# A change to a kernel

A Trainium2 kernel in raw Bass. Each change is traced through the code before it is run; then its result is given, and at the end why.

## The inputs

From the reference program:

~~~python
D_MODEL = 1024
BATCH = 1
SEQ = 256
DEPTH = 1
N_MEM = 256
EPS = 1e-6
NEG = -1e30
A_HEADS = 16
A_HEAD_DIM = 64
A_WIDTH = A_HEADS * A_HEAD_DIM
MOBA_BLOCK = 256
MOBA_TOPK = 3
MOBA_Q_CHUNK = 32
ROPE_THETA = 10000.0
B_HEADS = 8
B_KEY_DIM = 128
B_VAL_DIM = D_MODEL // B_HEADS
B_KEY_WIDTH = B_HEADS * B_KEY_DIM
B_VAL_WIDTH = B_HEADS * B_VAL_DIM
HGRN_CHUNK = 64
X_HEADS = 4
X_HEAD_DIM = D_MODEL // X_HEADS
FFN_HIDDEN = ((8 * D_MODEL + 3 * 256 - 1) // (3 * 256)) * 256
IN_WIDTHS = (A_WIDTH, A_WIDTH, A_WIDTH, B_KEY_WIDTH, B_KEY_WIDTH, B_VAL_WIDTH, B_VAL_WIDTH, D_MODEL, D_MODEL)
IN_WIDTH = A_WIDTH * 3 + B_KEY_WIDTH * 2 + B_VAL_WIDTH * 2 + D_MODEL * 2
DEPTH_2 = 2
N_MIXERS = 4
HEAD_DIM = 64
Q_BLOCK = 128
D_FF = 2816
NEG_2 = -1e30
FORCE = 1e9
NSA_HQ = 16
NSA_HKV = 4
CMP_BLOCK = 32
CMP_STRIDE = 16
CMP_HIDDEN = 256
SEL_BLOCK = 64
SEL_TOPK = 16
NSA_WINDOW = 512
NSA_IN = NSA_HQ * HEAD_DIM + 6 * NSA_HKV * HEAD_DIM + 3 * NSA_HQ
DIFF_H = 8
GDN_H = 8
def setup_inputs(seed=0):
    out = dict(first_inputs(seed))
    for name, value in second_inputs(seed + 1).items():
        if name != "x":
            out[name + "_2"] = value
    return out
def setup_inputs(seed=0):
    import zlib
    import numpy as np
    out = dict(_drawn_inputs(seed))
    spreads = {}
    factors = {'norm_mix_g': 3.833,
     'hgrn_norm_g': 5.602,
     'norm_x_g': 8.0,
     'norm_mem_g': 8.0,
     'norm_ffn_g': 2.885,
     'ffn1_norm_2': 4.095,
     'mix_norm_2': 2.791,
     'ffn2_norm_2': 5.061,
     'nsa_q_norm_2': 8.0,
     'nsa_k_norm_2': 8.0,
     'nsa_cmp_pos_2': 7.91,
     'diff_q_norm_2': 5.183,
     'diff_k_norm_2': 6.27,
     'diff_subln_2': 6.478}
    for name, (base, spread) in spreads.items():
        noise = np.random.default_rng([zlib.crc32(name.encode()), seed]).standard_normal(out[name].shape)
        drawn = base * np.exp(spread * noise) if base else spread * noise
        out[name] = __import__('jax').numpy.asarray(drawn.astype(out[name].dtype))
    for name, factor in factors.items():
        out[name] = (out[name] * factor).astype(out[name].dtype)
    return out
~~~

## The kernel

This version passes the check below. Parts that the changes do not touch are left out, as marked.

~~~python
import math
from contextlib import ExitStack
import numpy as np
import concourse.bass as bass
from concourse import mybir
D = 1024
S = 256
FF = 2816
EPS = 1e-6
NEG = -1e30
LAM_INIT = 0.8 - 0.6 * math.exp(-0.3 * 1)
PCOLS = {}
def _pcols():
    at = 0
# ... lines 15 to 24 left out
CCOLS = {}
def _ccols():
    at = 0
# ... lines 28 to 35 left out
NSLOPE = [float(np.float32(2.0) ** np.float32(-8.0 * (i + 1) / 16)) for i in range(16)]
DSLOPE = [float(np.float32(2.0) ** np.float32(-8.0 * (i + 1) / 8)) for i in range(8)]
HALVES = (64, 32, 16, 8, 4, 2, 1)
# ... lines 39 to 41 left out
        at, n = CCOLS[name]
# ... lines 43 to 48 left out
    dist = np.concatenate([p[:, None] - p[None, :], 128 + p[:, None] - np.arange(256)[None, :]], 1)
# ... lines 50 to 60 left out
    bias = np.where(dc >= 0, -sl * dc, NEG).reshape(128, 480)
# ... lines 62 to 69 left out
        self.sem, self.step, self.n, self.at = sem, step, 0, {}
    def tick(self, key):
        self.n += self.step
        self.at[key] = self.n
        return self.sem
# ... lines 75 to 77 left out
    def wait_ge(self, signal, key):
        value = signal.at.get(key, 0) if self.counting else signal.at[key]
        if self.seen.get(signal.sem, 0) < value:
            self.seen[signal.sem] = value
            self.e.wait_ge(signal.sem, value)
# ... lines 83 to 90 left out
    def add(name, ids, src=None):
        for i in ids:
            units.append(((name, i), A[src or name][i], 2048, False))
    def ffn(w_in, w_out):
        for c in range(11):
            add(w_in, (c, 11 + c))
        for i in range(16):
            units.append(((w_out, i), A[w_out][i], 1408, False))
# ... lines 99 to 109 left out
    for half in range(2):
# ... lines 111 to 114 left out
    for half in range(2):
# ... lines 116 to 124 left out
def program(nc, A, out):
# ... lines 126 to 132 left out
    add, sub, mult, amax = ALU.add, ALU.subtract, ALU.mult, ALU.max
# ... lines 134 to 143 left out
    with ctx:
        def sb(name, shape, dt=f32):
            return ctx.enter_context(nc.sbuf_tensor(name, shape, dt))
        def signal(name, step=1):
            s = Signal(ctx.enter_context(nc.semaphore("s_" + name)), step)
            SIGNALS.append(s)
            return s
# ... lines 151 to 156 left out
        HT = sb("HT", [128, 8, S])
# ... lines 158 to 162 left out
        TMP = sb("TMP", [128, 3, 512])
        STAT = sb("STAT", [128, 768])
# ... lines 165 to 172 left out
        FB = sb("FB", [128, NB * 2048 + 1024 + 2048])
# ... lines 174 to 180 stand in the diff
        SQ, RS, T2 = TMP[:, 0, :], TMP[:, 1, :], TMP[:, 2, :]
        raw = [signal(f"raw{i}", 16) for i in range(NRAW)]
        small = {n: signal("in_" + n, 16) for n in ("x0", "x1", "w0", "x", "con", "par", "pos", "msk", "mem", "cc", "w2", "lam")}
# ... lines 184 to 187 left out
        ssq = signal("ssq")
# ... lines 189 to 192 left out
        hgrn_o = signal("hgrn_o")
# ... lines 194 to 204 left out
        gated = signal("gated")
# ... lines 206 to 211 stand in the diff
        silu = signal("silu")
# ... lines 213 to 216 left out
        parts = signal("parts")
        rscaled = signal("rscaled")
        cols = signal("cols")
        hrow = signal("hrow")
        lb_done = signal("lb")
        msk_done = signal("mskd")
        table_v = signal("table_v")
        fg_done = signal("fgd")
        scan = signal("scan")
# ... lines 226 to 231 stand in the diff
        scaled = signal("scaled")
        maxed = signal("maxed")
        recip = signal("recip")
# ... lines 235 to 240 left out
        normed = signal("normed")
# ... lines 242 to 254 stand in the diff
        stat_of = {}
        stat_at = [0]
        def stat(name, n):
            if name not in stat_of:
                stat_of[name] = stat_at[0]
                stat_at[0] += n
                assert stat_at[0] <= 768, "STAT"
            return STAT[:, stat_of[name]:stat_of[name] + n]
        def F(i):
            if i == 0:
                return F0
            return FA[:, (i - 1) * 2048:i * 2048] if i <= NA else FB[:, (i - 1 - NA) * 2048:(i - NA) * 2048]
        def tiles(ap, t):
            return ap.rearrange("p (k t) -> p k t", t=t)
        def bc(ap, n, axis):
            u = ap.unsqueeze(axis)
            shape = list(u.shape)
            shape[axis] = n
            return u.to_broadcast(shape)
        def par(name, i=None):
            at, n = PCOLS[name]
            return PAR[:, at:at + n] if i is None else PAR[:, at + i:at + i + 1]
        def con(name):
            at, n = CCOLS[name]
            return CON[:, at:at + n]
        def half(buf, n):
            return buf[:, n * 512:n * 512 + 512]
# ... lines 282 to 286 left out
        ident, ones64, ones128 = con("ident"), con("ones64"), con("ones128")
        eps = con("eps")
        QA, KA, VA, GA, BT, KB, IB, OG, QB = [F(i) for i in range(1, 10)]
        OA, GB = QA, HT[:, :, :].rearrange("p k t -> p (k t)")
        OB, MB, MEM = QB, OG, IB
# ... lines 292 to 305 stand in the diff
        kd = [tiles(F(2)[:, n * 1024:n * 1024 + 1024], 256) for n in range(2)]
# ... lines 307 to 314 left out
        PC = F(7).rearrange("p (j h n) -> p j h n", j=2, h=32)[:, :, 0:16, :]
# ... lines 316 to 322 left out
        DIAGS = {"nsa": [F(4)[:, n * 256:n * 256 + 256] for n in range(8)],
                 "diff": [F(7)[:, n * 256:n * 256 + 256] for n in range(8)]}
        def slot(name, i):
# ... lines 326 to 331 stand in the diff
        gv = gates.rearrange("p (j h c) -> p j h c", j=2, c=3)
# ... lines 333 to 339 left out
        def pt_former(name, i):
            at = {"moba": i, "nsa": 16 + i, "diff": 48 + i // 2}[name] - 3
            if at < 0:
                return None
# ... lines 344 to 350 stand in the diff
            r = RN[stage][:, 0:256]
# ... lines 352 to 354 left out
        def tensor(e, counting):
# ... lines 356 to 368 left out
            def mm(o, l, r, start=True, stop=True):
                return e.matmul(o, l, r, start=start, stop=stop)
# ... lines 371 to 420 left out
            def norm_sum(stage):
# ... lines 422 to 433 stand in the diff
                x = two(XN[stage])
# ... lines 435 to 450 left out
            def scores(name, i, qh, kh, ready):
                b = take("aux", (name, "s", i))
                for s, k in ready:
                    q.wait_ge(s, k)
                mm(b[:, 0:128], qh(0), kh[:, 0:128])
                mm(b[:, 128:384], qh(1), kh).then_inc(scored.tick((name, i)), 1)
                empties((name, "s", i), (scaled, (name, i)))
# ... lines 458 to 498 left out
            def chunk(r):
                at = {"b": 1, "qb": 3, "qa": 5, "ka": 7, "og": 13, "ga": 19, "gb": 21}
                ids = {"b": 16, "qb": 12, "qa": 0, "ka": 4, "og": 24, "ga": 28, "gb": 32}
                for g, r0 in at.items():
                    if r0 <= r < r0 + 2:
                        for n in (2 * (r - r0), 2 * (r - r0) + 1):
                            if (g, n) == ("b", 0):
                                first_unit()
                                norm_sum("mix")
                            elif g in ("qa", "ka"):
                                unit_T(("w_in", ids[g] + n), xT, "mix", 8, (swapped, (g, n, 3)), (cosd, (g, n)))
                            else:
                                unit_T(("w_in", ids[g] + n), xT, "mix", 8, (rscaled, (g, n)))
                for name, c0, r0 in (("va", 4, 9), ("ib", 10, 11)):
                    if r0 <= r < r0 + 2:
                        c = r - r0
                        proj_N("w_in", c0 + c, xT, "mix", 8, lambda j: (copied, (name, c, j)))
            def moba(i):
                if 0 <= i < 16:
                    scores("moba", i, lambda j: head(QA, i)[:, j * 128:j * 128 + 128], head(KA, i), [(roped, ("ka", 3))])
                if 0 <= i - 2 < 16:
                    turn_over("moba", i - 2)
                h = i - 3
                if 0 <= h < 16:
                    if h % 2 == 0:
                        take("open", ("moba", "o", h // 2))
                        empties(("moba", "o", h // 2), (pair, ("moba", h // 2)))
                    rows = h % 2 * 64
                    for c in range(2):
                        q.wait_ge(copied, ("va", c, 1))
                    weigh("moba", h, in_bank(("moba", "o", h // 2))[rows:rows + 64, 0:256],
                          lambda s: tiles(VA, D)[:, s, h * 64:h * 64 + 64])
            def products(lv, lhs, rhs):
                for g in range(4):
                    b = take("aux", ("level", lv, g))
                    for n in range(4):
                        at = (4 * g + n) * 128
# ... lines 536 to 538 left out
            def hgrn(i):
                if i == 0:
                    q.wait_ge(kb_done, 3)
                    q.wait_ge(qb_done, 3)
                    products(7, KB, QB)
# ... lines 544 to 555 stand in the diff
                        for n in range(4):
                            t = mm(b[:, n * 128:n * 128 + 128], o3[:, 4 * g + n, 0, :], o3[:, 4 * g + n, 1, :])
                        t.then_inc(leveled.tick(("rest", g)), 1)
# ... lines 559 to 784 left out
                    weigh("diff", i - 5, b[:, h % 2 * 256:h % 2 * 256 + 256], lambda s: tiles(VD, D)[:, s, h * 128:h * 128 + 128])
# ... lines 786 to 789 left out
        def scalar(e, counting):
# ... lines 791 to 805 left out
            def norm_hi(stage, k, src):
                q.wait_ge(small["par"], 0)
                e.activation(two(XN[stage])[0][:, k, :], src, ACT.Copy, scale=gain(stage, k)).then_inc(xhi.tick((stage, k)), 1)
# ... lines 809 to 814 stand in the diff
                q.wait_ge(small["con"], 0)
                q.wait_ge(ssq, stage)
# ... lines 817 to 862 left out
            def ffn(stage, w_in, w_out, after):
# ... lines 864 to 875 left out
                for m in range(8):
                    asked((w_out, 2 * m))
                    asked((w_out, 2 * m + 1))
                    if after:
                        chunk_hi(after, m)
# ... lines 881 to 888 stand in the diff
                if pt_former(name, i) is not None:
                    q.wait_ge(weighed, pt_former(name, i))
                e.activation(PT[:, pt_slot(name, i), :], in_bank((name, "t", i))[:, 0:384], ACT.Copy).then_inc(
# ... lines 892 to 897 left out
            q.wait_ge(small["w0"], 0)
            e.activation(WH[:, 0, 0:1024], RAW[:, 0, 0:1024], ACT.Copy).then_inc(hi_done.tick("first half"), 1)
            q.wait_ge(raw[0], 0)
# ... lines 901 to 906 stand in the diff
                e.activation(x, x, ACT.Exp).then_inc(lb_exp.tick(n), 1)
            def first(g, n):
# ... lines 909 to 919 left out
                if g in ("qa", "ka"):
# ... lines 921 to 928 left out
                    for c in range(4):
                        src = in_bank(("w_in", i))[(c ^ 1) * 32:(c ^ 1) * 32 + 32, :]
                        e.activation(TMP[c * 32:c * 32 + 32, n % 2, :], src, ACT.Copy).then_inc(swapped.tick((g, n, c)), 1)
            def second(g, n):
# ... lines 933 to 938 stand in the diff
# ... lines 939 to 946 left out
            def chunk(r):
# ... lines 948 to 965 left out
                for name, c0, r0, buf in (("va", 4, 9, VA), ("ib", 10, 11, IB)):
                    if r0 <= r < r0 + 2:
                        c = r - r0
                        rows_copy("w_in", c0 + c, (name, c), lambda j: tiles(buf, D)[:, j, c * 512:c * 512 + 512], "mix")
# ... lines 970 to 975 stand in the diff
                QK = (GA, GB)[lv % 2]
                q.wait_ge(level_v, (lv, "d"))
                q.wait_ge(level_v, (lv, "e"))
                e.activation(QK, QK, ACT.Exp).then_inc(decay.tick(lv), 1)
            def hgrn(i):
                if i == 1:
                    prepare(0)
                if 2 <= i < 8:
                    prepare(i - 1)
                if i == 8:
                    b3, o3 = [z.rearrange("p (h b c) -> p h b c", h=8, b=2) for z in (BT, GB)]
                    q.wait_ge(leveled, (5, 3))
                    q.wait_ge(scan, (3, 3))
                    e.activation(o3[:, :, 1, :], b3[:, :, 1, :], ACT.Exp).then_inc(decay.tick(("rest", 1)), 1)
                    q.wait_ge(level_v, ("rest", "e"))
                    e.activation(o3[:, :, 0, :], o3[:, :, 0, :], ACT.Exp).then_inc(decay.tick(("rest", 0)), 1)
                if i == 9:
                    for g in range(2):
                        q.wait_ge(leveled, ("rest", g))
                        q.wait_ge(zeroed, "sh")
                        copy(("rest", g), SHb[:, 4 * g:4 * g + 4, 1, :], tiles(in_bank(("rest", g))[:, :], 128))
# ... lines 997 to 1018 left out
                        high_part(("ob", h), tiles(OB, 256)[:, h, :], XS, h * 256, 256)
# ... lines 1020 to 1027 left out
            for j in range(8):
                asked(("w_br_hgrn", j) if j < 4 else ("wkv_x", j - 4))
                if j < 4:
                    if j == 0:
                        q.wait_ge(small["mem"], 0)
# ... lines 1033 to 1038 stand in the diff
                if j == 4:
# ... lines 1040 to 1054 left out
            def cross_exp(h):
                st, b = stat(("x", h), 4), in_bank(("xs", h))
                q.wait_ge(xmax, (h, 1))
# ... lines 1058 to 1069 stand in the diff
                if h == 2:
# ... lines 1071 to 1198 left out
        def vector(e, counting):
# ... lines 1200 to 1213 left out
            def norm_lo(stage, k, src):
# ... lines 1215 to 1220 stand in the diff
                e.tensor_tensor(tiles(dst, 256), tiles(in_bank(UNITS[u][0])[:, :], 256), r_of(stage), mult).then_inc(rscaled.tick(key), 1)
# ... lines 1222 to 1227 stand in the diff
                h = HT[:, k, :]
                if factor == 1.0:
                    e.tensor_tensor(h, h, src, add).then_inc(hrow.tick((stage, k)), 1)
                else:
                    e.scalar_tensor_tensor(h, src, factor, h, mult, add).then_inc(hrow.tick((stage, k)), 1)
            def out_units(stage, name, before, after):
                for n in range(4):
                    asked((name, n))
                    for m in range(2):
                        k = 2 * n + m
                        q.wait_ge(*((used, U[(name, n)]) if m else (half0, (name, n))))
# ... lines 1239 to 1246 stand in the diff
                    q.wait_ge(rstd, "final2")
                    e.tensor_tensor(R1[:, 0:256], R1[:, 0:256], in_bank(("norm", stage))[:, 256:512], mult).then_inc(cols.tick("final"), 1)
# ... lines 1249 to 1260 left out
                        e.scalar_tensor_tensor(HT[:, c, :], HT[:, c, :], par("final_g", c), RR, mult, mult).then_inc(hrow.tick(("final", c)), 1)
# ... lines 1262 to 1266 left out
                for m in range(8):
                    asked((w_out, 2 * m))
                    asked((w_out, 2 * m + 1))
# ... lines 1270 to 1287 stand in the diff
                e.reciprocal(r, r).then_inc(recip.tick((name, i)), 1)
                q.wait_ge(recip, (name, i))
# ... lines 1290 to 1304 left out
            e.tensor_tensor(WL[:, 0, 0:1024], RAW[:, 0, 0:1024], WH[:, 0, 0:1024].bitcast(f32), sub).then_inc(lo_done.tick("first half"), 1)
            q.wait_ge(hi_done, 0)
            e.tensor_tensor(WL[:, 0, 1024:2048], RAW[:, 0, 1024:2048], WH[:, 0, 1024:2048].bitcast(f32), sub).then_inc(lo_done.tick(0), 1)
# ... lines 1308 to 1314 stand in the diff
            q.wait_ge(lb_done, "max")
            e.tensor_tensor(l0, par("lb0"), lb, sub).then_inc(lb_done.tick(0), 1)
            e.tensor_tensor(l1, par("lb1"), lb, sub).then_inc(lb_done.tick(1), 1)
            q.wait_ge(lb_exp, 1)
            e.tensor_tensor(l1, l0, l1, add).then_inc(lb_done.tick("sum"), 1)
# ... lines 1320 to 1354 left out
                    e.tensor_tensor(z, z, r_of("mix", 1), mult).then_inc(table_v.tick(("r", n)), 1)
# ... lines 1356 to 1371 left out
            def second(g, n):
                if g == "b":
# ... lines 1374 to 1381 left out
                    for m in range(4):
                        oo = o[:, m * 128:m * 128 + 128]
                        e.tensor_tensor_scan(oo, con("one"), oo, 0.0, mult, add).then_inc(scan.tick((n, m)), 1)
                if g == "qb":
                    o = half(QB, n)
# ... lines 1387 to 1393 stand in the diff
# ... lines 1394 to 1406 left out
            def chunk(r):
                for g, r0, i in GROUPS:
                    if r == r0 and g == "qa":
                        tables()
                    if r0 <= r < r0 + 2:
                        for n in (2 * (r - r0), 2 * (r - r0) + 1):
                            asked(("w_in", i + n))
                            follow((g, n))
                if r in (9, 15):
                    follow()
                    follow()
                for c0, r0 in ((4, 9), (10, 11)):
                    if r0 <= r < r0 + 2:
                        for n in range(2):
                            asked(("w_in", 2 * (c0 + r - r0) + n))
# ... lines 1422 to 1428 stand in the diff
                if 0 <= h < 16 and h % 2 == 1:
                    q.wait_ge(weighed, ("moba", h))
                    e.tensor_copy(tiles(OA, 256)[:, h // 2, :], in_bank(("moba", "o", h // 2))[:, 0:256]).then_inc(pair.tick(("moba", h // 2)), 1)
# ... lines 1432 to 1439 left out
            def prepare(lv):
                hs, QK = HALVES[lv], (GA, GB)[lv % 2]
                v = "p (g two s) -> p g two s"
                q4, b4, o4 = [z.rearrange(v, two=2, s=hs) for z in (QB, BT, QK)]
                bm = b4[:, :, 0, hs - 1:hs].to_broadcast([128, 1024 // hs, hs])
                q.wait_ge(scan, (3, 3))
                q.wait_ge(qb_done, 3)
                if lv >= 2:
                    q.wait_ge(leveled, (lv - 2, 3))
# ... lines 1449 to 1461 stand in the diff
# ... lines 1462 to 1465 left out
                if i == 8:
                    b3, o3, q3 = [z.rearrange("p (h b c) -> p h b c", h=8, b=2) for z in (BT, GB, QB)]
                    end = b3[:, :, 0, 127:128].to_broadcast([128, 8, 128])
                    q.wait_ge(leveled, (5, 3))
# ... lines 1470 to 1475 stand in the diff
                    q.wait_ge(level_v, ("rest", "q"))
                    for g in range(4):
                        q.wait_ge(hgrn_o, g)
                        e.tensor_copy(half(OB, g), in_bank(("ob", g))[:, :]).then_inc(ob_done.tick(g), 1)
                if i in (11, 12):
                    for g in (2 * i - 22, 2 * i - 21):
                        ob = half(OB, g)
# ... lines 1483 to 1492 left out
                        low_part(("ob", h), tiles(OB, 256)[:, h, :], XS, h * 256, 256)
# ... lines 1494 to 1503 left out
            for j in range(8):
                asked(("w_br_hgrn", j) if j < 4 else ("wkv_x", j - 4))
# ... lines 1506 to 1511 stand in the diff
                    scale(("kx", j - 5), U[("wkv_x", j - 5)], half(KX, j - 5), "mem")
# ... lines 1513 to 1540 left out
            def cross_recip(h):
                st = stat(("x", h), 4)
                q.wait_ge(expd, ("x", h, 1))
                e.reciprocal(st[:, 2:4], st[:, 2:4]).then_inc(recip.tick(("x", h)), 1)
# ... lines 1545 to 1551 left out
# ... lines 1552 to 1559 stand in the diff
# ... lines 1560 to 1629 left out
            e.tensor_scalar(ncol, RN["mix_0"][:, 256:260:2], -1.0, None, mult).then_inc(cols.tick("ncol"), 1)
# ... lines 1631 to 1671 left out
            e.tensor_tensor(s3, s3, bc(mx, 15, 2), sub).then_inc(cmp_v.tick("sub"), 1)
            for i in range(39):
                if i == 1:
                    q.wait_ge(cmp_act, "sc")
                    e.tensor_reduce(mx, s3, X, add).then_inc(cmp_v.tick("sum"), 1)
# ... lines 1677 to 1684 left out
                    q.wait_ge(zeroed, "pc")
                    for j in range(2):
# ... lines 1687 to 1695 stand in the diff
                    settle("nsa", i - 1, gv[:, :, h, 1 + n])
# ... lines 1697 to 1710 left out
            e.tensor_tensor(lam4[:, 2:3], lam4[:, 1:2], lam4[:, 0:1], sub).then_inc(lam_v.tick("diff"), 1)
# ... lines 1712 to 1725 left out
            for n in range(8, 12):
# ... lines 1727 to 1735 stand in the diff
# ... lines 1736 to 1741 left out
            out_units("diff", "diff_w_out", "ffn1_1", "ffn2_1")
# ... lines 1743 to 1873 stand in the diff
                e.dma_start(GB[:, n * 1024:n * 1024 + 1024], A["x"][:, n * 1024:n * 1024 + 1024]).then_inc(small[f"x{n}"].tick(0), 16)
# ... lines 1875 to 1946 left out
    parts = [
        col(a("norm_mix_g")[0]), col(a("hgrn_norm_g")[0]), col(a("norm_x_g")[0]), col(a("norm_mem_g")[0]), col(a("norm_ffn_g")[0]),
        col(a("ffn1_norm_2")[0]), col(a("ffn1_norm_2")[1]), col(a("mix_norm_2")[0]), col(a("mix_norm_2")[1]),
        col(a("ffn2_norm_2")[0]), col(a("ffn2_norm_2")[1]), col(lbl[0]), col(lbl[1]),
        twice(a("nsa_q_norm_2")[0]), twice(nk[0]), twice(nk[1]), twice(nk[2]),
        twice(a("diff_q_norm_2")[0]), twice(a("diff_k_norm_2")[0]), col(a("diff_subln_2")[0]), posed(cp[0]), posed(cp[1]),
# ... lines 1953 to 1984 left out
~~~

## The check

Each version is built for the chip and then run in the instruction-level simulator with its race detector on. The run must end, and the outputs must be finite and agree with the reference within bounds. A version can fail by a data race, a semaphore race, a deadlock, NaN or inf, wrong values, a read of memory that it has not written, or a refusal by the build. The simulator fills memory that was never written with NaN and refuses most reads of bytes that still belong to an earlier tile.

## Change 1, to the kernel above

~~~diff
--- before.py
+++ after.py
@@ -174,7 +174,6 @@
         EA = FB[:, NB * 2048:NB * 2048 + 3072]
         E0, F0 = EA[:, 0:1024], EA[:, 1024:3072]
         COS, SIN = E0[:, 0:256], E0[:, 256:512]
-        BIA = E0[:, 0:768].rearrange("p (n c) -> p n c", n=2)
         SH = EA.rearrange("p (h c) -> p h c", c=384)
         SHb = SH[:, :, :].rearrange("p h (b c) -> p h b c", c=128)
         banks = [ctx.enter_context(nc.psum_tensor(f"bank{i}", [128, 512], f32)) for i in range(8)]
@@ -206,6 +205,9 @@
         logf = signal("logf")
         table = signal("table")
         swapped = signal("swapped")
+        kb_done = signal("kb")
+        p_norm = signal("p_norm")
+        sqd = signal("sqd")
         decay = signal("decay")
         expd = signal("expd")
         pt_done = signal("pt")
@@ -226,6 +228,8 @@
         qb_done = signal("qb")
         roped = signal("roped")
         cosd = signal("cosd")
+        rope_t = signal("rope_t")
+        acc = signal("acc")
         og_done = signal("ogd")
         level_v = signal("level_v")
         put = signal("put")
@@ -242,13 +246,7 @@
         kdup_v = signal("kdup_v")
         cmp_v = signal("cmp_v")
         lam_v = signal("lam_v")
-        kb_done = signal("kb")
-        rope_t = signal("rope_t")
         zeroed = signal("zeroed")
-        level_p = signal("level_p")
-        biased = signal("biased")
-        p_norm = signal("p_norm")
-        acc = signal("acc")
         sr_done = signal("sr")
         cmp_p = signal("cmp_p")
         block = ctx.enter_context(nc.Block())
@@ -292,14 +290,14 @@
         KX, VX, QX = F(9), F(7), F(3)
         PX, PXT = tiles(F(4), 512), tiles(F(8), 512)
         ROOTS = [F0[:, 1024:1536], F0[:, 1536:2048]]
-        R1, ACC, SQA, SQB = F0[:, 0:264], F0[:, 264:520], F0[:, 520:776], F0[:, 776:1032]
-        ACC2, RR = F0[:, 1032:1288], F0[:, 1288:1544]
+        R1, ACC, SQA, RR = F0[:, 0:264], F0[:, 264:776], F0[:, 776:1288], F0[:, 1288:1544]
+        ACC2, SQB = F(1)[:, 0:512], F(1)[:, 512:1024]
         RN = {"mix": R0, "mem": R0, "x": R1, "ffn": R0, "ffn1_0": R1, "mix_0": R0, "ffn2_0": R1, "ffn1_1": R0, "mix_1": R1,
               "ffn2_1": R0}
         XN = {n: XR for n in RN} | {"x": XS, "ffn2_0": XM, "ffn2_1": XM}
         GAIN = {"mix": "norm_mix_g", "mem": "norm_mem_g", "x": "norm_x_g", "ffn": "norm_ffn_g"}
-        SQX = F(3)
-        ACC_BEFORE = {"x": "mem", "ffn": "x", "mix_0": "ffn1_0", "ffn2_0": "mix_0", "ffn1_1": "ffn2_0", "mix_1": "ffn1_1",
+        SQX, SQM = F(3), F(9)
+        SUM_BEFORE = {"x": "mem", "ffn": "x", "ffn1_0": "ffn", "mix_0": "ffn1_0", "ffn2_0": "mix_0", "ffn1_1": "ffn2_0", "mix_1": "ffn1_1",
                       "ffn2_1": "mix_1"}
         WITH_COLS = ("mix", "mem", "mix_0", "mix_1")
         QN, VN, CMP, BLK = F(1), F(3), F(4), F(5)
@@ -326,6 +324,8 @@
             return SLOTS[name][i % len(SLOTS[name])]
         def former(name, i):
             return i - len(SLOTS[name])
+        def slope(name, i):
+            return {"moba": lambda: 1.0, "nsa": lambda: NSLOPE[i // 2], "diff": lambda: DSLOPE[i // 2]}[name]()
         def heavy(name, i):
             return name != "diff" or i % 2 == 1
         gates = stat("gates", 96)
@@ -344,7 +344,7 @@
             return ("moba", at) if at < 16 else ("nsa", at - 16) if at < 48 else ("diff", 2 * (at - 48) + 1)
         BEFORE = {"x": "w_out", "ffn": "wo_x", "ffn1_0": "ffn", "mix_0": "ffn1_0", "ffn2_0": "nsa", "ffn1_1": "ffn2_0",
                   "mix_1": "ffn1_1", "ffn2_1": "diff"}
-        fgg, fg2 = stat("fgg", 8), stat("fg2", 8)
+        fgg = stat("fgg", 8)
         def gain(stage, k):
             return fgg[:, k:k + 1] if stage == "ffn1_0" else par(GAIN.get(stage, stage), k)
         def r_of(stage, n=2):
@@ -422,12 +422,16 @@
                 b = take("aux", ("norm", stage))
                 q.wait_ge(small["con"], 0)
                 q.wait_ge(acc, (stage, "all"))
-                t = mm(b[:, 0:256], ones128, ACC)
+                for n in range(2):
+                    t = mm(b[:, 0:256], ones128, ACC[:, n * 256:n * 256 + 256], n == 0, n == 1)
                 if stage in WITH_COLS:
                     for j in range(2):
-                        t = mm(b[:, 256 + 2 * j:258 + 2 * j], ACC[:, j * 128:j * 128 + 128], ones128[:, 0:2])
+                        for n in range(2):
+                            at = n * 256 + j * 128
+                            t = mm(b[:, 256 + 2 * j:258 + 2 * j], ACC[:, at:at + 128], ones128[:, 0:2], n == 0, n == 1)
                 if stage == "ffn1_0":
-                    t = mm(b[:, 256:512], ones128, ACC2)
+                    for n in range(2):
+                        t = mm(b[:, 256:512], ones128, ACC2[:, n * 256:n * 256 + 256], n == 0, n == 1)
                 t.then_inc(ssq.tick(stage), 1)
                 empties(("norm", stage), (rinv, stage))
             def ffn(stage, w_in, w_out):
@@ -544,12 +548,12 @@
                 if 2 <= i < 9:
                     lv = i - 2
                     q.wait_ge(level_v, (lv, "q"))
-                    q.wait_ge(level_p, (lv, "k"))
+                    q.wait_ge(level_v, (lv, "k"))
                     QK = (GA, GB)[lv % 2]
                     products(lv, QK, QK)
                 if i == 9:
                     q.wait_ge(level_v, ("rest", "q"))
-                    q.wait_ge(level_p, ("rest", "k"))
+                    q.wait_ge(level_v, ("rest", "k"))
                     o3 = GB.rearrange("p (h b c) -> p h b c", h=8, b=2)
                     for g in range(2):
                         b = take("aux", ("rest", g))
@@ -809,6 +813,18 @@
             def chunk_hi(stage, k):
                 q.wait_ge(hrow, (BEFORE[stage], k))
                 norm_hi(stage, k, HT[:, k, :])
+                if k % 2 == 0:
+                    return
+                n = k // 2
+                if n == 0:
+                    q.wait_ge(ssq, SUM_BEFORE[stage])
+                elif n >= 2:
+                    q.wait_ge(acc, (stage, n - 1))
+                if stage == "ffn1_0":
+                    for m in (k - 1, k):
+                        e.activation((SQB if n else ACC2)[:, m % 2 * 256:m % 2 * 256 + 256], HT[:, m, :], ACT.Square, scale=par("final_g", m)).then_inc(
+                            sqd.tick((stage, "g", m)), 1)
+                e.activation(SQA if n else ACC, HT[:, k - 1:k + 1, :].rearrange("p k t -> p (k t)"), ACT.Square).then_inc(sqd.tick((stage, n)), 1)
             def rsqrt_mean(stage):
                 n = 260 if stage in WITH_COLS else 256
                 b, r = in_bank(("norm", stage)), RN[stage][:, 0:n]
@@ -881,8 +897,8 @@
             def scores(name, i):
                 s, st = slot(name, i), stat((name, i), 4)
                 for n, (a, z) in enumerate(((0, 128), (128, 384))):
-                    q.wait_ge(maxed, (name, i, n))
-                    e.activation(s[:, a:z], s[:, a:z], ACT.Exp, bias=st[:, n:n + 1], accum_out=st[:, 2 + n:3 + n]).then_inc(
+                    q.wait_ge(maxed, (name, i, n if name == "moba" else 1))
+                    e.activation(s[:, a:z], s[:, a:z], ACT.Exp, scale=slope(name, i), bias=st[:, n:n + 1], accum_out=st[:, 2 + n:3 + n]).then_inc(
                         expd.tick((name, i, n)), 1)
             def turn_over(name, i):
                 q.wait_ge(posed, (name, i))
@@ -901,6 +917,7 @@
             e.activation(WH[:, 0, 1024:2048], RAW[:, 0, 1024:2048], ACT.Copy).then_inc(hi_done.tick(0), 1)
             split[0] = 1
             ahead(2)
+            e.activation(SQX, GB, ACT.Square).then_inc(sqd.tick("mix"), 1)
             l0, l1 = stat("l0", 8), stat("l1", 8)
             for n, x in enumerate((l0, l1)):
                 q.wait_ge(lb_done, n)
@@ -933,6 +950,7 @@
                 if g == "b":
                     o = half(BT, n)
                     q.wait_ge(fg_done, (n, 1))
+                    e.activation(half(KB, n), o, ACT.Identity, scale=-1.0, bias=con("one")[:, 0:1]).then_inc(kb_done.tick(n), 1)
                     q.wait_ge(kb_done, n)
                     e.activation(o, o, ACT.Ln).then_inc(logf.tick(n), 1)
             GROUPS = [("b", 1, 16), ("qb", 3, 12), ("qa", 5, 0), ("ka", 7, 4), ("og", 13, 24), ("ga", 19, 28), ("gb", 21, 32)]
@@ -970,6 +988,12 @@
             def moba(i):
                 if 0 <= i < 16:
                     scores("moba", i)
+                if 0 <= i - 1 < 16:
+                    m = i - 1
+                    s, r = slot("moba", m), stat(("moba", m), 4)[:, 2:4]
+                    q.wait_ge(recip, ("moba", m))
+                    for n, (a, z) in enumerate(((0, 128), (128, 384))):
+                        e.activation(s[:, a:z], s[:, a:z], ACT.Copy, scale=r[:, n:n + 1]).then_inc(p_norm.tick(("moba", m, n)), 1)
                 if 0 <= i - 2 < 16:
                     turn_over("moba", i - 2)
             def prepare(lv):
@@ -1033,6 +1057,9 @@
                         q.wait_ge(used, U[("w_in", 35)])
                     for k in (2 * j, 2 * j + 1):
                         norm_hi("mem", k, tiles(MEM, 256)[:, k, :])
+                    if j == 0:
+                        q.wait_ge(parts, ("ob", 7))
+                        e.activation(SQM, MEM, ACT.Square).then_inc(sqd.tick("mem"), 1)
                 if j == 5:
                     rsqrt_mean("mem")
                 moba(12 + j)
@@ -1058,12 +1085,22 @@
                 for j in range(2):
                     e.activation(PX[:, h, j * 256:j * 256 + 256], b[:, j * 256:j * 256 + 256], ACT.Exp, bias=st[:, j:j + 1],
                                  scale=1.0 / 16, accum_out=st[:, 2 + j:3 + j]).then_inc(expd.tick(("x", h, j)), 1)
+            def cross_scale(h):
+                st = stat(("x", h), 4)
+                q.wait_ge(recip, ("x", h))
+                for j in range(2):
+                    p = PX[:, h, j * 256:j * 256 + 256]
+                    e.activation(p, p, ACT.Copy, scale=st[:, 2 + j:3 + j]).then_inc(p_norm.tick(("x", h, j)), 1)
             cross_exp(0)
             cross_exp(1)
+            cross_scale(0)
             asked(("wkv_x", 4))
+            cross_scale(1)
             cross_exp(2)
             asked(("wkv_x", 5))
+            cross_scale(2)
             cross_exp(3)
+            cross_scale(3)
             rows_copy("wkv_x", 2, ("vx", 0), lambda j: tiles(VX, D)[:, j, 0:512], "mem")
             asked(("wkv_x", 6))
             for h in range(4):
@@ -1215,6 +1252,18 @@
                 hi, lo = two(XN[stage])
                 q.wait_ge(xhi, (stage, k))
                 e.scalar_tensor_tensor(lo[:, k, :], src, gain(stage, k), hi[:, k, :].bitcast(f32), mult, sub).then_inc(parts.tick((stage, k)), 1)
+            def chunk_lo(stage, k):
+                q.wait_ge(hrow, (BEFORE[stage], k))
+                norm_lo(stage, k, HT[:, k, :])
+                n = k // 2
+                if k in (3, 5, 7):
+                    q.wait_ge(sqd, (stage, n))
+                    if n >= 2:
+                        q.wait_ge(acc, (stage, n - 1))
+                    e.tensor_tensor(ACC, ACC, SQA, add).then_inc(acc.tick((stage, n if stage == "ffn1_0" or k < 7 else "all")), 1)
+                    if stage == "ffn1_0":
+                        q.wait_ge(sqd, (stage, "g", k))
+                        e.tensor_tensor(ACC2, ACC2, SQB, add).then_inc(acc.tick((stage, n if k < 7 else "all")), 1)
             def scale(key, u, dst, stage):
                 q.wait_ge(rinv, stage)
                 q.wait_ge(used, u)
@@ -1222,6 +1271,11 @@
             def low_part(key, src, buf, at, n):
                 q.wait_ge(xhi, key)
                 e.tensor_tensor(buf[:, 1, at:at + n], src, buf[:, 0, at:at + n].bitcast(f32), sub).then_inc(parts.tick(key), 1)
+            def add_up(squares, stage):
+                h = squares[:, 0:1024]
+                e.tensor_tensor(h, h, squares[:, 1024:2048], add).then_inc(acc.tick((stage, 1)), 1)
+                q.wait_ge(acc, (stage, 1))
+                e.tensor_tensor(ACC, h[:, 0:512], h[:, 512:1024], add).then_inc(acc.tick((stage, "all")), 1)
             def add_block(stage, k, src, factor, before):
                 if before:
                     q.wait_ge(hrow, (before, k))
@@ -1239,8 +1293,7 @@
                         if before is None:
                             q.wait_ge(small["x"], 0)
                         add_block(stage, k, in_bank((name, n, "half", m))[:, 0:256], 1.0, before)
-                        q.wait_ge(hrow, (stage, k))
-                        norm_lo(after, k, HT[:, k, :])
+                        chunk_lo(after, k)
             def ffn(stage, w_in, w_out, before, after, factor):
                 asked((w_in, 0))
                 if stage == "ffn1_0":
@@ -1270,18 +1323,23 @@
                     q.wait_ge(used, U[(w_out, 2 * m + 1)])
                     add_block(stage, m, in_bank((w_out, "sum", m))[:, 0:256], factor, before)
                     if after:
-                        q.wait_ge(hrow, (stage, m))
-                        norm_lo(after, m, HT[:, m, :])
-            def scores(name, i, bias):
+                        chunk_lo(after, m)
+            def scores(name, i):
                 s, b, st = slot(name, i), in_bank((name, "s", i)), stat((name, i), 4)
                 q.wait_ge(scored, (name, i))
                 if former(name, i) >= 0:
                     j = former(name, i)
                     q.wait_ge(posed, (name, j if heavy(name, j) else j + 1))
-                e.scalar_tensor_tensor(s, b[:, 0:384], 0.125, bias, mult, add).then_inc(scaled.tick((name, i)), 1)
+                if name == "moba":
+                    e.scalar_tensor_tensor(s, b[:, 0:384], 0.125, con("causal"), mult, add).then_inc(scaled.tick((name, i)), 1)
+                else:
+                    e.scalar_tensor_tensor(s, b[:, 0:384], 0.125 / slope(name, i), con("dist"), mult, sub).then_inc(scaled.tick((name, i)), 1)
                 q.wait_ge(scaled, (name, i))
                 for n, (a, z) in enumerate(((0, 128), (128, 384))):
                     e.tensor_reduce(st[:, n:n + 1], s[:, a:z], X, amax, negate=True).then_inc(maxed.tick((name, i, n)), 1)
+                if name != "moba":
+                    q.wait_ge(maxed, (name, i, 1))
+                    e.tensor_scalar(st[:, 0:2], st[:, 0:2], slope(name, i), None, mult).then_inc(maxed.tick((name, i, 1)), 1)
             def settle(name, i, factor=None):
                 r = stat((name, i), 4)[:, 2:4]
                 q.wait_ge(expd, (name, i, 1))
@@ -1308,7 +1366,8 @@
             split[0] = 1
             ahead(2)
             e.tensor_tensor(fgg, par("final_g"), par("ffn1_0"), mult).then_inc(lb_done.tick("fgg"), 1)
-            e.tensor_tensor(fg2, par("final_g"), par("final_g"), mult).then_inc(lb_done.tick("fg2"), 1)
+            q.wait_ge(sqd, "mix")
+            add_up(SQX, "mix")
             l0, l1, lb, oml = stat("l0", 8), stat("l1", 8), stat("lb", 8), stat("oml", 8)
             q.wait_ge(small["par"], 0)
             e.tensor_tensor(lb, par("lb0"), par("lb1"), amax).then_inc(lb_done.tick("max"), 1)
@@ -1387,7 +1446,8 @@
                     q.wait_ge(gated, ("qb", n))
                     e.scalar_tensor_tensor(o, o, 128.0 ** -0.5, TMP[:, n % 2, :], mult, mult).then_inc(qb_done.tick(n), 1)
                 if g in ("qa", "ka"):
-                    o = half(QA if g == "qa" else KA, n)
+                    o, z = half(QA if g == "qa" else KA, n), TMP[:, n % 2, :]
+                    e.tensor_tensor(tiles(z, 256), tiles(z, 256), bc(SIN, 2, 1), mult).then_inc(rope_t.tick((g, n)), 1)
                     q.wait_ge(rope_t, (g, n))
                     q.wait_ge(cosd, (g, n))
                     e.tensor_tensor(o, o, TMP[:, n % 2, :], add).then_inc(roped.tick((g, n)), 1)
@@ -1422,7 +1482,7 @@
             def moba(i):
                 if 0 <= i < 16:
                     q.wait_ge(small["con"], 0)
-                    scores("moba", i, con("causal"))
+                    scores("moba", i)
                 if 0 <= i - 1 < 16:
                     settle("moba", i - 1)
                 h = i - 3
@@ -1449,13 +1509,16 @@
                 elif lv == 1:
                     q.wait_ge(xhi, ("mix", 7))
                     q.wait_ge(parts, ("mix", 7))
-                    q.wait_ge(acc, ("mix", "sq", 1))
+                    q.wait_ge(sqd, "mix")
                 else:
                     q.wait_ge(msk_done, 0)
                 e.tensor_tensor(o4[:, :, 1, :], b4[:, :, 1, :], bm, sub).then_inc(level_v.tick((lv, "d")), 1)
                 e.tensor_tensor(o4[:, :, 0, :], bm, b4[:, :, 0, :], sub).then_inc(level_v.tick((lv, "e")), 1)
                 q.wait_ge(decay, lv)
                 e.tensor_tensor(o4[:, :, 1, :], o4[:, :, 1, :], q4[:, :, 1, :], mult).then_inc(level_v.tick((lv, "q")), 1)
+                k4 = KB.rearrange(v, two=2, s=hs)
+                q.wait_ge(kb_done, 3)
+                e.tensor_tensor(o4[:, :, 0, :], o4[:, :, 0, :], k4[:, :, 0, :], mult).then_inc(level_v.tick((lv, "k")), 1)
             def hgrn(i):
                 if i == 0:
                     products(7)
@@ -1470,6 +1533,9 @@
                     e.tensor_tensor(o3[:, :, 0, :], end, b3[:, :, 0, :], sub).then_inc(level_v.tick(("rest", "e")), 1)
                     q.wait_ge(decay, ("rest", 1))
                     e.tensor_tensor(o3[:, :, 1, :], o3[:, :, 1, :], q3[:, :, 1, :], mult).then_inc(level_v.tick(("rest", "q")), 1)
+                    k3 = KB.rearrange("p (h b c) -> p h b c", h=8, b=2)
+                    q.wait_ge(decay, ("rest", 0))
+                    e.tensor_tensor(o3[:, :, 0, :], o3[:, :, 0, :], k3[:, :, 0, :], mult).then_inc(level_v.tick(("rest", "k")), 1)
                 if 2 <= i < 9:
                     products(i - 2)
                 if i == 10:
@@ -1506,6 +1572,10 @@
                 if j < 4:
                     for k in (2 * j, 2 * j + 1):
                         norm_lo("mem", k, tiles(MEM, 256)[:, k, :])
+                    if j == 1:
+                        q.wait_ge(sqd, "mem")
+                        q.wait_ge(hgrn_o, 3)
+                        add_up(SQM, "mem")
                 if 1 <= j <= 4:
                     branch_b(j - 1)
                 if j >= 5:
@@ -1552,8 +1622,8 @@
             asked(("wkv_x", 5))
             cross_recip(2)
             cross_max(3)
+            cross_recip(3)
             asked(("wkv_x", 6))
-            cross_recip(3)
             asked(("wkv_x", 7))
             asked(("wo_x", 0))
             for h in range(4):
@@ -1687,9 +1757,7 @@
                         e.tensor_tensor(PC[:, j, :, 0:15], s4[:, j, :, :], bc(mx[:, j * 16:j * 16 + 16], 15, 2), mult).then_inc(
                             cmp_v.tick(("pc", j)), 1)
                 if i < 32:
-                    h = i // 2
-                    q.wait_ge(biased, ("nsa", h))
-                    scores("nsa", i, BIA[:, h % 2, :])
+                    scores("nsa", i)
                 if 0 <= i - 1 < 32:
                     h, n = (i - 1) // 2, (i - 1) % 2
                     q.wait_ge(gated, "gate")
@@ -1727,9 +1795,7 @@
                 asked(("diff_w_in", n))
             for i in range(22):
                 if i < 16:
-                    h = i // 2
-                    q.wait_ge(biased, ("diff", h))
-                    scores("diff", i, BIA[:, h % 2, :])
+                    scores("diff", i)
                 if 0 <= i - 1 < 16:
                     q.wait_ge(lam_v, "subln")
                     settle("diff", i - 1, lam4[:, 2:3].to_broadcast([128, 2]) if i % 2 == 0 else None)
@@ -1743,131 +1809,26 @@
             ffn("ffn2_1", "f2i1", "f2o1", "diff", None, 0.5)
         def gpsimd(e, counting):
             q = Queue(e, counting)
-            def squares(stage, k, src):
-                if k == 0:
-                    if stage != "mem":
-                        q.wait_ge(ssq, ACC_BEFORE[stage])
-                    e.tensor_tensor(ACC, src, src, mult).then_inc(acc.tick((stage, "sum", 0)), 1)
-                    return
-                if k >= 2:
-                    q.wait_ge(acc, (stage, "sum", k - 1))
-                e.tensor_tensor(SQA, src, src, mult).then_inc(acc.tick((stage, "sq", k)), 1)
-                q.wait_ge(acc, (stage, "sq", k))
-                e.tensor_tensor(ACC, ACC, SQA, add).then_inc(acc.tick((stage, "all") if k == 7 else (stage, "sum", k)), 1)
-            def squares_final(k):
-                if k:
-                    q.wait_ge(acc, ("ffn1_0", "sum", k - 1))
-                else:
-                    q.wait_ge(ssq, "ffn")
-                e.tensor_tensor(SQA, HT[:, k, :], HT[:, k, :], mult).then_inc(acc.tick(("ffn1_0", "sq", k)), 1)
-                q.wait_ge(acc, ("ffn1_0", "sq", k))
-                e.tensor_scalar(SQB, SQA, fg2[:, k:k + 1], None, mult).then_inc(acc.tick(("ffn1_0", "sq2", k)), 1)
-                if k:
-                    e.tensor_tensor(ACC, ACC, SQA, add).then_inc(acc.tick(("ffn1_0", "sum1", k)), 1)
-                    q.wait_ge(acc, ("ffn1_0", "sq2", k))
-                    e.tensor_tensor(ACC2, ACC2, SQB, add).then_inc(acc.tick(("ffn1_0", "all" if k == 7 else "sum", *(() if k == 7 else (k,)))), 1)
-                else:
-                    e.tensor_copy(ACC, SQA).then_inc(acc.tick(("ffn1_0", "sum1", k)), 1)
-                    q.wait_ge(acc, ("ffn1_0", "sq2", k))
-                    e.tensor_copy(ACC2, SQB).then_inc(acc.tick(("ffn1_0", "sum", k)), 1)
-            def out_squares(stage, after):
-                for k in range(8):
-                    q.wait_ge(hrow, (stage, k))
-                    if after == "ffn1_0":
-                        squares_final(k)
-                    else:
-                        squares(after, k, HT[:, k, :])
-            def ffn(stage, after):
+            def ffn(stage):
                 for c in range(11):
                     q.wait_ge(silu, (stage, c))
                     if c >= 4:
                         q.wait_ge(parts, (stage, "act", c - 4))
                     e.tensor_tensor(tiles(half(F(4), c % 4), 256), tiles(half(F(3), c % 4), 256), r_of(stage), mult).then_inc(sr_done.tick((stage, c)), 1)
-                if after:
-                    out_squares(stage, after)
-            for n in range(2):
-                h = slice(n * 1024, n * 1024 + 1024)
-                q.wait_ge(small[f"x{n}"], 0)
-                e.tensor_tensor(SQX[:, h], GB[:, h], GB[:, h], mult).then_inc(acc.tick(("mix", "sq", n)), 1)
-            for w in (1024, 512, 256):
-                q.wait_ge(acc, ("mix", "sq", 1) if w == 1024 else ("mix", "sum", 2 * w))
-                e.tensor_tensor(ACC if w == 256 else SQX[:, 0:w], SQX[:, 0:w], SQX[:, w:2 * w], add).then_inc(
-                    acc.tick(("mix", "all") if w == 256 else ("mix", "sum", w)), 1)
-            def post(g, n):
-                if g == "b":
-                    q.wait_ge(fg_done, (n, 1))
-                    e.tensor_scalar(half(KB, n), half(BT, n), -1.0, 1.0, mult, add).then_inc(kb_done.tick(n), 1)
-                if g in ("qa", "ka"):
-                    o = TMP[:, n % 2, :]
-                    q.wait_ge(swapped, (g, n, 3))
-                    q.wait_ge(table_v, ("r", 1))
-                    e.tensor_tensor(tiles(o, 256), tiles(o, 256), bc(SIN, 2, 1), mult).then_inc(rope_t.tick((g, n)), 1)
-            def chunk(r):
-                for g, r0 in (("b", 1), ("qa", 5), ("ka", 7)):
-                    if r0 <= r < r0 + 2:
-                        for n in (2 * (r - r0), 2 * (r - r0) + 1):
-                            post(g, n)
-            def moba(i):
-                if 0 <= i - 1 < 16:
-                    m = i - 1
-                    s, r = slot("moba", m), stat(("moba", m), 4)[:, 2:4]
-                    q.wait_ge(recip, ("moba", m))
-                    for n, (a, z) in enumerate(((0, 128), (128, 384))):
-                        e.tensor_scalar(s[:, a:z], s[:, a:z], r[:, n:n + 1], None, mult).then_inc(p_norm.tick(("moba", m, n)), 1)
-            def prepare(lv):
-                hs, QK = HALVES[lv], (GA, GB)[lv % 2]
-                k4, o4 = [z.rearrange("p (g two s) -> p g two s", two=2, s=hs) for z in (KB, QK)]
-                q.wait_ge(decay, lv)
-                e.tensor_tensor(o4[:, :, 0, :], o4[:, :, 0, :], k4[:, :, 0, :], mult).then_inc(level_p.tick((lv, "k")), 1)
-            def hgrn(i):
-                if i == 0:
-                    q.wait_ge(roped, ("ka", 3))
-                    e.memset(SH[:, :, :], 0.0).then_inc(zeroed.tick("sh"), 1)
-                if i == 1:
-                    prepare(0)
-                if 2 <= i < 8:
-                    prepare(i - 1)
-                if i == 8:
-                    o3, k3 = [z.rearrange("p (h b c) -> p h b c", h=8, b=2) for z in (GB, KB)]
-                    q.wait_ge(decay, ("rest", 0))
-                    e.tensor_tensor(o3[:, :, 0, :], o3[:, :, 0, :], k3[:, :, 0, :], mult).then_inc(level_p.tick(("rest", "k")), 1)
-            for r in range(1, 23):
-                chunk(r)
-                moba(r - 11)
-                hgrn(r - 9)
-            q.wait_ge(small["mem"], 0)
-            for j in range(8):
-                squares("mem", j, tiles(MEM, 256)[:, j, :])
-                moba(12 + j)
-            out_squares("w_out", "x")
-            for h in range(4):
-                st = stat(("x", h), 4)
-                q.wait_ge(recip, ("x", h))
-                for j in range(2):
-                    p = PX[:, h, j * 256:j * 256 + 256]
-                    e.tensor_scalar(p, p, st[:, 2 + j:3 + j], None, mult).then_inc(p_norm.tick(("x", h, j)), 1)
-            out_squares("wo_x", "ffn")
-            ffn("ffn", "ffn1_0")
-            ffn("ffn1_0", "mix_0")
+            q.wait_ge(roped, ("ka", 3))
+            e.memset(SH[:, :, :], 0.0).then_inc(zeroed.tick("sh"), 1)
+            ffn("ffn")
+            ffn("ffn1_0")
+            q.wait_ge(hrow, ("ffn1_0", 7))
             e.memset(F(6)[:, 0:1024], 0.0).then_inc(zeroed.tick("hid"), 1)
             for kt in range(2):
                 q.wait_ge(cmp_v, ("hid", 1))
                 q.wait_ge(zeroed, "hid")
                 e.tensor_copy(HR[:, kt], bc(HID[:, kt, :, :], 4, 2)).then_inc(cmp_p.tick(("hr", kt)), 1)
-            e.memset(F(7), 0.0).then_inc(zeroed.tick("pc"), 1)
-            def bias(name, h, slopes):
-                if h >= 2:
-                    q.wait_ge(scaled, (name, 2 * (h - 2) + 1))
-                e.tensor_scalar(BIA[:, h % 2, :], con("dist"), -slopes[h], None, mult).then_inc(biased.tick((name, h)), 1)
-            for h in range(16):
-                bias("nsa", h, NSLOPE)
-            out_squares("nsa", "ffn2_0")
-            ffn("ffn2_0", "ffn1_1")
-            ffn("ffn1_1", "mix_1")
-            for h in range(8):
-                bias("diff", h, DSLOPE)
-            out_squares("diff", "ffn2_1")
-            ffn("ffn2_1", None)
+            e.memset(PC, 0.0).then_inc(zeroed.tick("pc"), 1)
+            ffn("ffn2_0")
+            ffn("ffn1_1")
+            ffn("ffn2_1")
         def sync(e, counting):
             q = Queue(e, counting)
             for n in range(2):
~~~

### Trace

1. Hunks in order.
- `BIA` removed from `E0`.
- Signals `sqd` added, `level_p` and `biased` removed, others moved.
- `ACC` and `SQA` become 512 wide in `F0`. `ACC2` and `SQB` move to `F(1)`, and `SQM = F(9)` is new.
- `ACC_BEFORE` becomes `SUM_BEFORE` with an `ffn1_0` entry. `slope` is added, `fg2` removed.
- `norm_sum` sums two halves by matmul. HGRN products wait on `level_v`.
- Scalar takes the squares, `KB`, the moba scaling and the cross scaling.
- Vector takes the adds, the `SIN` product, the decay-times-`KB` products and the slope arithmetic.
- Vector issues `cross_recip(3)` earlier.
- GpSimd keeps two memsets, `HR`, `sr` and a smaller `PC` memset.

2. Layout. `F0` now holds 0:264, `ACC` 264:776, `SQA` 776:1288 and `RR` 1288:1544. These are disjoint. `SQA` crosses `ROOTS[0]` at 1024:1288. The users of `ROOTS` are left out. `SQA` is written only from `chunk_hi` after `hrow` of that stage, so any Vector read of `ROOTS` issued and waited before the block add is past. No printed line conflicts.

3. Mix squares. Is x loaded when Scalar runs `e.activation(SQX, GB, ACT.Square)`? No wait on `x0` or `x1` is printed beside it, and the lines just before `small["w0"]` are left out. Vector runs `fgg` from `PAR` before its printed wait on `par`. That fits an earlier `norm_lo("mix", k)` that waits `xhi`, which would put `norm_hi("mix", k)` and its x waits ahead on Scalar. This is an inference from left-out lines and remains a risk, not a finding.

4. `add_up(SQX, "mix")` adds 0:1024 and 1024:2048 in place, waits `acc (mix,1)`, then adds 0:512 and 512:1024 into `ACC`. `ACC` then holds two 256-token tiles, and `norm_sum` adds them with start on n=0 and stop on n=1. The column form reads 0:128 with 256:384, then 128:256 with 384:512, the right tokens. Each group is finished before the next start in the same bank, so clearing the written-bits, as the Trainium skill's PSUM page describes, harms nothing.

5. Running squares, ordinary stage.
- k=1: Scalar waits `ssq` of `SUM_BEFORE` and writes `ACC`.
- k=3: it writes `SQA`. Vector waits `sqd (stage,1)`, which also covers the earlier `sqd (stage,0)` from the same queue, adds, and ticks `acc (stage,1)`.
- k=5: Scalar waits `acc (stage,1)` before reusing `SQA`.
- k=7: it waits `acc (stage,2)`, and Vector ticks `all`.

Each needed `xhi` is issued before the wait on `acc`, so no cycle forms.

6. Stage `ffn1_0`. `acc (stage,1)` is ticked twice, so which value is waited? Scalar is emitted before Vector and sees the counting pass's last value, the `ACC2` add. Vector's own later wait sees its own last tick. Scalar's wait protects `SQA` and `SQB`; Vector's orders its own in-place adds into `ACC` and `ACC2`. For k=7 the first tick uses n=3 and the second `all`. Squares scaled by `final_g` equal the old `fg2` product. Printed FFN scratch is `F(3)` and `F(4)`, and the activation storage is left out, so nothing printed clashes.

7. `KB`. Identity with scale -1 and bias `con("one")[:,0:1]` gives 1-f, ahead of the in-place Ln, with `kb_done` waited between them. `con("one")` is an operand of the 128-wide scan, so column 0 exists. Vector waits `kb_done 3` and `decay` before the product in `prepare`. The `rest` product waits `decay ("rest",0)`, and the tensor queue waits the matching `level_v` key.

8. Rope. GpSimd used to wait `swapped (g,n,3)` and `table_v ("r",1)`. Vector now multiplies `z` by `SIN` with no such wait printed in `second`. Is the write by Scalar ordered? Scalar's swap and Vector's cosine product both read the bank of one unit. The Trainium skill's PSUM page says two engines reading one bank and quadrant at once collide, so the passing kernel must order them. If `first` on Vector waits `swapped` before `cosd`, the new product is covered. If Scalar waits `cosd` first, it is a race. Those lines are left out. Completion of the table is likewise needed by the cosine read. The question stays open as the main risk.

9. SH memset waits `roped (ka,3)`. That follows every `SIN` product and the use of the mix sum, so `E0` and `F0` are free.

10. Moba order. Scalar at i runs exp(i), scales i-1 after `recip`, then turns over i-2. Vector at i runs scores(i), then settle(i-1). Trip 1: `recip 0` needs only `expd 0`. Middle trip 8: scale 7 precedes the transpose of 7, which the tensor queue does at 9. Trip 16 scales 15. No cycle with the printed slot wait.

11. Mem squares. Scalar waits `parts ("ob",7)` before overwriting `F(9)`; its own high parts are covered by that wait too, since Vector's `low_part` waits their `xhi`. Vector has issued those low parts before its j loop, so it does not depend on Scalar's j=0. Vector at j=1 waits `sqd "mem"` and `hgrn_o 3`, so the tensor queue has left `SH` before `ACC` is written. `KX` overwrites `F(9)` after `rinv mem`. Closed.

12. Cross scaling. Scalar does exp 2, asked 5, scale 2, exp 3, scale 3, then asks 6. Vector must give `recip 3` before asking 6, and the diff moves it exactly there. Vector's order around `recip 0` and `recip 1` is left out; nothing printed forms a cycle.

13. Slopes. Vector forms qk/(8m) - dist and its negated maximum times m. Exp with scale m gives m(s-max), the old value. Division by 2^-8 does not bring masked values near overflow: 1e34 times a slope stays finite. The second tick of `maxed (name,i,1)` is the one Scalar waits for, since its counting value is the last.

14. Clears. `PC` zeroes 16 of 32 h rows per j, the whole `PC` view. The `hid` memset gets an explicit `hrow ("ffn1_0",7)` wait in place of the removed loop. `sr` writes to `F(4)` still follow `silu`. `HT` reads by Square are covered through `sqd`, `acc` and `ssq` before later overwrites.

15. No printed line shows a certain fault. The riskiest new access is Vector's `SIN` product on `TMP` written by Scalar; it closes only if the left-out cosine line waits `swapped`, which the shared bank makes plausible. Second is the x wait before the first Square. The arithmetic, the buffer reuse and the rearranged `recip` order all hold. The forecast is a pass, with a data race as the alternative.

Verdict before the run: it passes the check (chance of passing: 70 in 100).

### Result

The version passed the check. It also gave the right result on a Trainium2 chip.

## Why change 1 passed

A near version failed with a data race:

~~~text
RaceCondition: Single-core race (core 0)
WRITE(STAT) without proper synchronization with prior op READ(STAT) which is Activation instruction #610, but this WRITE is only synchronized with Activation instructions through #604.
Prior Instruction I-2117 : ACT Activation wait:S[s_maxed]>=33 out=[dt.float32@SB_set:[[1536, 128], [1, 128]], dt.float32@STAT_set+208:[[768, 128], [1, 1]]] in=[dt.float32@SB_set:[[1536, 128], [1, 128]], dt.float32@STAT_set+206:[[768, 128], [1, 1]], 0.7071067690849304, 0] func=ActivationFunctionType.Exp  update:S[s_expd]++1
[cut]
~~~

From that version to this one:

~~~diff
--- before.py
+++ after.py
@@ -898,5 +898,5 @@
                 s, st = slot(name, i), stat((name, i), 4)
                 for n, (a, z) in enumerate(((0, 128), (128, 384))):
-                    q.wait_ge(maxed, (name, i, n))
+                    q.wait_ge(maxed, (name, i, n if name == "moba" else 1))
                     e.activation(s[:, a:z], s[:, a:z], ACT.Exp, scale=slope(name, i), bias=st[:, n:n + 1], accum_out=st[:, 2 + n:3 + n]).then_inc(
                         expd.tick((name, i, n)), 1)
~~~

The easiest place to break is the score statistics. For nsa and diff, Vector now ticks `maxed` three times per score: the two `tensor_reduce` ops, then a `tensor_scalar` that rewrites both bias columns, `st[:, 0:2]`, in place.

The third tick reuses key `(name, i, 1)`, so Scalar's wait under that key takes the last value. Key `(name, i, 0)` still means the first reduce alone.

Here `q.wait_ge(maxed, (name, i, n if name == "moba" else 1))` makes both Exp calls wait for the rewrite. In the near version the n=0 Exp waited on key 0. Moba uses 16 × 2 = 32 ticks, so nsa score 0 has ticks 33, 34 and 35. The message shows `wait:S[s_maxed]>=33`, scale 0.7071 (`NSLOPE[0]`) and bias `STAT_set+206`, which is that Exp released two ticks early.

The message does not name the writing instruction. It is likely the `tensor_scalar`, which has no wait on Scalar's read. The read could also take the unscaled maximum. Moba has no rewrite, so key n is enough there.

The deciding rule comes from the code and the message: an operand rewritten in place may be read only after the rewrite's tick, unless the rewrite itself is ordered after that read.

The trace in hindsight. The forecast was right. Step 13 decided the real hazard, though thinly: it saw that the second tick of `maxed (name,i,1)` is the one Scalar waits for, but never quoted the conditional key that makes the n=0 Exp wait for it too. Key 0 would have released that Exp at 33 instead of 35.



Steps 3, 8 and 12 rested on left-out lines, and step 6 did for activation storage. The simulator pass settles that the checker finds no race in the first Square's input, the `SIN` product on `TMP` or the cross order. The separate chip run gave the right result. The closing step ranked the `SIN` product and the x wait as the riskiest places and did not list the bias rewrite.

To carry over. When a change adds an in-place rewrite after a value's producer has already ticked, check the key of every reader that needs the rewritten value, for every index, and confirm that each resolves to the rewrite's tick and not to the first producer's.
